# A change to a kernel

A Trainium2 kernel in raw Bass. Each change is traced through the code before it is run; then its result is given, and at the end why.

## The inputs

From the reference program:

~~~python
D_MODEL = 1024
BATCH = 1
SEQ = 512
DEPTH = 2
HEAD_DIM = 64
BLOCK = 128
EPS = 1e-6
NEG = -1e30
A_HEADS = 8
A_KV_HEADS = 2
IDX_HEADS = 8
IDX_DIM = 64
TOPK_MAX = 256
LRU_WIDTH = 512
LRU_BLOCKS = 8
CONV_WIDTH = 4
LRU_C = 8.0
C_HEADS = 8
Q_LORA = 256
KV_LORA = 128
QK_NOPE = 64
QK_ROPE = 32
V_DIM = 64
ROPE_THETA = 10000.0
D_HEADS = 8
D_KV_HEADS = 2
WINDOW = 128
N_BRANCH = 4
BRANCH_WIDTH = 512
N_ALIBI = A_HEADS + D_HEADS
D_FF = 2816
IN_SPLITS = (A_HEADS * HEAD_DIM, A_KV_HEADS * HEAD_DIM, A_KV_HEADS * HEAD_DIM,
             IDX_HEADS * IDX_DIM, IDX_DIM, IDX_HEADS,
             LRU_WIDTH, LRU_WIDTH,
             Q_LORA, KV_LORA + QK_ROPE,
             D_HEADS * HEAD_DIM, D_KV_HEADS * HEAD_DIM, D_KV_HEADS * HEAD_DIM,
             N_BRANCH * D_MODEL)
IN_WIDTH = sum(IN_SPLITS)
kernel_name = "hybrid_gated_dsa_rglru_mla_swa_macaron"
gather_rows = jax.vmap(lambda rows, idx: rows[idx])
~~~

The reference program's inputs, by name, type and shape:

~~~text
x: float32 [1, 512, 1024]
c: float32 [1, 1024]
w_ada: float32 [2, 1024, 9216]
b_ada: float32 [2, 9216]
norm_g: float32 [2, 6, 1024]
ffn1_w_in: float32 [2, 1024, 5632]
ffn1_w_out: float32 [2, 2816, 1024]
w_in: float32 [2, 1024, 7656]
conv_w: float32 [2, 4, 512]
conv_b: float32 [2, 512]
lru_wa: float32 [2, 8, 64, 64]
lru_ba: float32 [2, 512]
lru_wx: float32 [2, 8, 64, 64]
lru_bx: float32 [2, 512]
lru_lambda: float32 [2, 512]
mla_g_q: float32 [2, 256]
mla_g_kv: float32 [2, 128]
mla_w_uq: float32 [2, 256, 768]
mla_w_ukv: float32 [2, 128, 1024]
swa_sinks: float32 [2, 8]
w_branch: float32 [2, 4, 512, 1024]
w_out: float32 [2, 1024, 1024]
ffn2_w_in: float32 [2, 1024, 5632]
ffn2_w_out: float32 [2, 2816, 1024]
~~~

## The kernel

This version passes the check below. Parts that the changes do not touch are left out, as marked.

~~~python
from contextlib import ExitStack
import numpy as np
import concourse.bass as bass
from concourse import mybir
F32 = mybir.dt.float32
F32R = mybir.dt.float32r
ALU = mybir.AluOpType
ACT = mybir.ActivationFunctionType
AX_X = mybir.AxisListType.X
P = 128
DEPTH, D, T, FF = 2, 1024, 512, 2816
KD = D // P
TB = T // P
FT = FF // P
HEADS, HD = 8, 64
NOPE, ROPE = 64, 32
# ... lines 17 to 21 left out
C_SCALE = (NOPE + ROPE) ** -0.5
# ... lines 23 to 26 left out
RING, LEAD = 4, 3
# ... lines 28 to 37 left out
VTOK_BANK = {"D": 7, "A": 3}
# ... lines 39 to 43 left out
S_SLOTS, PT_SLOTS = 4, 3
PARTS = 4
def mixer_schedule():
    def quarters(units):
        for it in units:
# ... lines 49 to 68 left out
    def merge(n):
        for mp in range(KD // 2):
            yield ("gate", n, 2 * mp)
# ... lines 72 to 79 stand in the diff
        if n % 3 == 2:
            yield fill.pop(0)
    rounds = [("topk", b, r) for b in range(1, TB) for r in range(TOPK // 8)]
# ... lines 83 to 110 left out
MIXER = list(mixer_schedule())
# ... lines 112 to 118 left out
U_BANK = {it: c for c, it in enumerate(it for it in MIXER if it[0] in ("in", "gate"))}
# ... lines 120 to 124 left out
        _d += 2
V_USES = _d
FFN_UNITS = 2 * FT + FT
# ... lines 128 to 134 stand in the diff
ADA_GROUPS = KD
PE_ROWS = 2
ADA_ROWS = [[[], [0], [1], [2]], [[3], [4], [5, 6], [7]]]
ADA_LOADS = [[[], [0, 1], [2], [3]], [[4], [5], [6], [7]]]
C_IN = 32
def ada_chunks(l, f):
    return ADA_FFN[f] - (2 if f == 1 and l == DEPTH - 1 else 0)
# ... lines 142 to 144 left out
    def __init__(self, sem, per_layer, start=0):
        self.sem, self.per_layer, self.start = sem, per_layer, start
    def at(self, l, n):
        return l * self.per_layer + (self.start + n)
def trunk_kernel(nc, stream, ada, ada0, pars, par0, cvec, ccol, consts, mixc, lruw, x_in, out):
    with ExitStack() as ctx:
        base = 16512
        marks = {}
        def at(name, shape, dt, where):
            return nc.alloc_sbuf_tensor_at(name, shape, dt, offset=base + where)
        K = 1024
# ... lines 156 to 161 left out
        M0 = 96 * K
# ... lines 163 to 185 left out
        yH = [at(f"y_high{i}", [P, 4, T], F32R, M0 + 16 * K * i) for i in range(2)]
        yL = [at(f"y_low{i}", [P, 4, T], F32R, M0 + 16 * K * i + 8 * K) for i in range(2)]
        qN = at("q_nope", [P, HEADS // 2, T], F32, M0 + 16 * K)
        qR = at("q_rope", [P, HEADS // 4, T], F32, M0 + 24 * K)
# ... lines 190 to 195 stand in the diff
        mixcs = at("mixer_consts", [P, 4 * T + 2 * P], F32, M0 + 48 * K)
        dist, causal, rope_cos, rope_sin = (mixcs[:, i * T:(i + 1) * T] for i in range(4))
        window = mixcs[:, 4 * T:4 * T + 2 * P]
        S0 = M0 + 57 * K
# ... lines 200 to 205 left out
        V0 = M0 + 69 * K
        mL = at("merged_low", [P, KD, T], F32R, V0)
        iq = at("iq", [P, 4, T], F32, V0)
# ... lines 209 to 215 stand in the diff
        av = at("av", [P, T], F32, V0 + 17 * K)
        dq = at("dq", [P, 4, T], F32, V0)
        dk = at("dk", [P, T], F32, M0 + 54 * K)
        dv = at("dv", [P, T], F32, M0 + 52 * K)
# ... lines 220 to 251 left out
        wi = tiny("wi", TB * 8)
# ... lines 253 to 259 left out
        sxe, msx, rsx = wi[:, 28:28 + TB], rsum[:, 0:TB], rsum[:, TB:2 * TB]
        nsink = parv[:, PAR["sink"]:PAR["sink"] + HEADS]
        lruv4 = tiny("lru_vectors", 4 * LRU_T)
        hba, hbx, sp4, nsp4 = (lruv4[:, LRU_T * i:LRU_T * (i + 1)] for i in range(4))
        lt = [skt[:, LRU_T * i:LRU_T * (i + 1)] for i in range(4)]
        assert base + C0 + marks["at"] <= nc.sbuf_usable_end, base + C0 + marks["at"] - nc.sbuf_usable_end
# ... lines 266 to 276 stand in the diff
        silu_col_ready = sig("silu_col_ready", 0)
        start_sq = sig("start_squares", 0)
# ... lines 279 to 299 left out
        ffn_lo = sig("ffn_lo", 2 * FT, 2)
# ... lines 301 to 327 left out
        lru_in = sig("lru_w_in", 16)
        u_evicted = sig("u_evicted", len(U_BANK), 2)
# ... lines 330 to 336 stand in the diff
        wi_psum = sig("wi_psum", 1)
        wi_ready = sig("wi_ready", 1)
        NI = HEADS * (TB - 1)
        dots_ready = sig("dots_ready", NI)
# ... lines 341 to 370 left out
        sp_exp = sig("softplus_exp", 1)
        sp_in = sig("softplus_in", 1)
# ... lines 373 to 398 stand in the diff
            eng.matmul(o, a, rhs_l, start=False, stop=False)
            return eng.matmul(o, b, rhs_h, start=False, stop=last)
        def token_product(eng, o, slot, kt, lhs_h, lhs_l, first, last):
            a, b = wH[:, slot, kt * T:(kt + 1) * T], wL[:, slot, kt * T:(kt + 1) * T]
            eng.matmul(o, lhs_h, a, start=first, stop=False)
            eng.matmul(o, lhs_l, a, start=False, stop=False)
            return eng.matmul(o, lhs_h, b, start=False, stop=last)
# ... lines 406 to 408 left out
        def wait_y(eng, l, n, tb, u_last):
            if tb < TB - 1:
                eng.wait_ge(y_done.sem, y_done.at(l, (TB - 1) * n + tb + 1))
            else:
                wait_unit(eng, l, u_last)
        block = ctx.enter_context(nc.Block())
        @block.sync
        def _(sp):
            sp.dma_start(c_row[:, :], cvec.partition_broadcast(P)).then_inc(consts_in.sem, 16)
            sp.dma_start(parv[:, 0:3 * KD], par0).then_inc(consts_in.sem, 16)
            sp.dma_start(skt[:, 0:KD], ccol).then_inc(consts_in.sem, 16)
            sp.dma_start(ident[:, :], consts[:, 0:P]).then_inc(consts_in.sem, 16)
            for tb in range(TB):
                sp.dma_start(x[:, tb], x_in[:, tb]).then_inc(x_loaded[tb].sem, 16)
            for g in range(KD):
                sp.dma_start(ada_start[:, 2 * g:2 * g + 2], ada0[:, 2 * g:2 * g + 2]).then_inc(ada_start_in[g].sem, 16)
                if g == 0:
                    for u in range(LEAD):
                        sp.dma_start(raw[:, u], stream[u]).then_inc(raw_full[u].sem, 16)
            sp.dma_start(raw[:, LEAD], stream[LEAD]).then_inc(raw_full[LEAD].sem, 16)
# ... lines 429 to 438 stand in the diff
                sp.wait_ge(ada_used.sem, ada_used.at(l, n + s - 1))
                sp.dma_start(ada_raw[:, s % 2], src.rearrange("a b p n -> p (a b n)")).then_inc(
                    ada_full[s % 2].sem, 16)
            sp.wait_ge(silu_ready.sem, 1)
            sp.dma_start(silu_dram, silu_start[0:1, :]).then_inc(silu_saved.sem, 16)
            sp.wait_ge(silu_saved.sem, 16)
            def save_gain(l, n):
                sp.wait_ge(gain_vec.sem, gain_vec.at(l, n + 1))
                sp.dma_start(gain_dram.rearrange("a (k p) -> p (a k)", p=P), vecC[:, :],
                             allow_slow_non_contiguous=True).then_inc(gain_saved.sem, 16)
# ... lines 449 to 454 stand in the diff
            def load_chunk(l, f, i, opened=0):
                c = i + (ADA_OUT + 1) * f
                for half in range(2):
                    for j in range(4):
                        if half or j >= opened:
                            load_unit(l, U_FFN[f] + j + RING, 2 * i + half)
                        for s in ADA_LOADS[half][j]:
                            load_ada(s, ada[bass.ds(l * NADA + c, 1), s:s + 1], l, 8 * c)
            for l in range(DEPTH):
                for f in range(2):
# ... lines 465 to 475 left out
                    for v in range(FT):
# ... lines 477 to 479 left out
                        if v == LEAD + 1:
                            save_gain(l, 2 * f)
                        if v == LEAD + 3:
                            load_gain(l, 2 * f)
                    if f == 0:
                        wait_unit(sp, l, U_FFN[0] + FFN_UNITS - 1)
# ... lines 486 to 491 stand in the diff
                                load_gain(l, 1)
                            if it == ("in", "rg", 0):
                                sp.wait_ge(pv_done.sem, pv_done.at(l, NS // 2))
                                sp.dma_start(lru_w[:, :, :], lruw[bass.ds(l, 1)].rearrange("a p t n -> p (a t) n")
                                             ).then_inc(lru_in.sem, 16)
            for i in range(2 * TB):
                tb, half = i // 2, slice(T * (i % 2), T * (i % 2) + T)
                sp.wait_ge(x_ready.sem, x_ready.at(DEPTH - 1, 2 * TB * 2 + i + 1))
                sp.dma_start(out[:, tb, half], x[:, tb, half]).then_inc(stored.sem, 16)
            sp.wait_ge(stored.sem, 16 * 2 * TB)
# ... lines 502 to 555 left out
        def bank_of(it):
            return bank[{"ckv": 2, "misc": 3}.get(it[1], U_BANK[it] % 2)]
        def evict(s, l, it, dst, scale=1.0):
            wait_unit(s, l, U_OF[it])
            s.activation(dst, bank_of(it)[:, :], ACT.Copy, scale=scale).then_inc(u_evicted.sem, 1)
        def merged_high(s, l, m0):
            for m in (m0, m0 + 1):
                s.wait_ge(merged_ready.sem, merged_ready.at(l, m + 1))
                s.activation(mH[:, m], merged[:, m], ACT.Copy).then_inc(mhi_ready.sem, 1)
# ... lines 565 to 569 left out
        def scalar_mixer(s, l, split_high, squares_0):
            for it in MIXER:
# ... lines 572 to 575 left out
                if kind == "in":
                    name, j = it[1], it[2]
                    if name == "cq":
                        evict(s, l, it, latent[:, j])
                        if j == 1:
                            split_high(s, l, U_OF[it] + LEAD)
                    elif name == "ckv":
                        evict(s, l, it, latent[:, 2])
                    elif name == "misc":
                        for i in range(CN):
                            s.wait_ge(u_evicted.sem, u_evicted.at(l, i + 1))
# ... lines 587 to 597 stand in the diff
                        evict(s, l, it, ak[:, :])
                    elif name == "av":
                        evict(s, l, it, av[:, :])
                    elif name == "dq":
                        evict(s, l, it, dq[:, j], -A_SCALE)
                    elif name == "dk":
                        s.wait_ge(qr_evicted.sem, qr_evicted.at(l, HEADS // 4))
                        s.wait_ge(kr_ready.sem, kr_ready.at(l, 1))
# ... lines 606 to 617 left out
                elif kind == "gate":
# ... lines 619 to 626 left out
                    wait_unit(s, l, U_OF[it])
                    s.activation(gate_t[:, m % 2], bank[U_BANK[it] % 2][:, :], ACT.Tanh, scale=0.5
                                 ).then_inc(u_evicted.sem, 1)
                elif kind == "branch" and it[1] == "B" and it[2] > 0:
                    merged_high(s, l, 2 * it[2] - 2)
                elif kind == "cnorm":
                    for j in range(CN):
                        s.wait_ge(u_ready.sem, u_ready.at(l, j + 1))
# ... lines 635 to 643 stand in the diff
                            s.wait_ge(kv_done.sem, kv_done.at(l, t + 1))
                        else:
                            wait_unit(s, l, U_OF[it])
                        src = bank[4 + t % 4]
                        if t < HEADS // 2:
                            s.activation(kN[:, t], src[:, :], ACT.Copy).then_inc(kv_evicted.sem, 1)
                        else:
                            s.activation(vC[:, t - HEADS // 2], src[:, :], ACT.Copy).then_inc(kv_evicted.sem, 1)
                elif kind == "index":
                    b, h = it[1], it[2]
                    n = HEADS * (b - 1) + h
                    s.wait_ge(dots_ready.sem, dots_ready.at(l, n + 1))
# ... lines 656 to 665 left out
                elif kind == "att":
                    st = it[1]
                    blk = y_block(st)
                    if blk is not None:
                        s.wait_ge(pv_done.sem, pv_done.at(l, HEADS * (blk + 1) // 2))
                        cols = slice(blk % TB * P, (blk % TB + 1) * P)
# ... lines 672 to 860 left out
        def vector_mixer(v, l, diagonal, normalise, gain_build, gains_0):
            for it in MIXER:
# ... lines 863 to 875 left out
                elif kind == "cbcast":
                    v.wait_ge(rs_ready.sem, rs_ready.at(l, 1))
                    diagonal(diag2[:, 0], 0)
                    v.drain()
                    diagonal(diag2[:, 1], TB).then_inc(diag2_ready.sem, 1)
# ... lines 881 to 912 stand in the diff
                    n = HEADS * (b - 1) + h
                    w = P * (b + 1)
# ... lines 915 to 921 left out
                    else:
                        v.scalar_tensor_tensor(pick[b][:, :], relu_sb[:, n % 2, 0:w], wi[:, c:c + 1], pick[b][:, :],
                                               ALU.mult, ALU.add).then_inc(index_added.sem, 1)
# ... lines 925 to 939 left out
                elif kind == "branch":
                    n, mp = it[1], it[2]
                    wait_unit(v, l, U_OF[it])
                    for m in (2 * mp, 2 * mp + 1):
                        gate = gate_t[:, m % 2]
                        v.wait_ge(u_evicted.sem, u_evicted.at(l, U_BANK[("gate", n, m)] + 1))
# ... lines 946 to 1292 left out
        def out_stage(pe, l, n, u0, units, lhs_h, lhs_l, k_ready, banks_1):
            half = units // 2
            def step(q, kt, tb):
# ... lines 1296 to 1302 stand in the diff
                    banks_1()
                slot = unit_ready(pe, l, u0 + q)
                for kt in range(2):
                    if q < half:
                        k_ready(2 * q + kt)
                    for tb in range(TB):
                        mm = step(q, kt, tb)
                mm.then_inc(unit_done[slot].sem, 1)
            if units == 2 * RING:
                banks_1()
            for tb in range(TB):
                for q in range(units - RING, units):
                    slot = unit_ready(pe, l, u0 + q)
                    for kt in range(2):
                        mm = step(q, kt, tb)
                    if tb == TB - 1:
                        mm.then_inc(unit_done[slot].sem, 1)
                if tb < TB - 1:
                    mm.then_inc(y_done.sem, 1)
        def opening(pe, l, n, units):
            def h_block(tb):
                pe.wait_ge(diag_ready.sem, diag_ready.at(l, TB * n + tb + 1))
                for j in range(KD):
                    at = 2 * P * (j % 2) + P * (tb % 2)
                    mm = pe.matmul(bank[4 + j // 2][:, at:at + P], x[:, tb, j * P:(j + 1) * P], diag[:, tb],
                                   start=True, stop=True)
                    if tb % 2 and j % 2:
                        mm.then_inc(tr_ready.sem, 1)
            def products(pair, k):
                cols = slice(2 * P * pair, 2 * P * (pair + 1))
                pe.wait_ge(h_ready.sem, h_ready.at(l, h_at(n) + KD * pair + k + 1))
                for j, slot in enumerate(slots):
                    mm = product(pe, bank[j][:, cols], slot, k * P, slice(0, P), hH[:, k, cols], hL[:, k, cols], k == 0,
                                 k == KD - 1)
                    if pair == 1 and k == KD - 1:
                        mm.then_inc(unit_done[slot].sem, 1)
# ... lines 1339 to 1351 left out
        def first_opening(pe):
# ... lines 1353 to 1363 left out
            def x_tile(j):
                if j >= 4:
                    pe.wait_ge(start_hu.sem, j - 3)
                for tb in range(TB):
                    mm = pe.transpose(bank[4 + j % 4][:, tb * P:(tb + 1) * P], x_start[:, tb, j * P:(j + 1) * P],
                                      ident[:, :])
                mm.then_inc(start_tr.sem, 1)
# ... lines 1371 to 1379 left out
            for k in range(KD):
# ... lines 1381 to 1387 left out
                for j, slot in enumerate(slots):
                    mm = product(pe, bank[j][:, :], slot, k * P, slice(0, P), hH[:, k], hL[:, k], k == 0, k == KD - 1)
                    if k == KD - 1:
                        mm.then_inc(unit_done[slot].sem, 1)
                if PE_ROWS - 1 <= k < KD - 2:
                    fill(1, 3)
        def tensor_mixer(pe, l):
            opening(pe, l, 0, [U_OF[it] for it in MIXER[:LEAD]])
            for it in MIXER[LEAD:]:
                if it[0] == "part":
                    part, it = it[2], it[1]
                    steps = range(part * KD // PARTS, (part + 1) * KD // PARTS)
                else:
                    steps = range((PARTS - 1) * KD // PARTS if it in PARTED else 0, KD)
# ... lines 1402 to 1408 stand in the diff
                        if it[1] != "misc":
                            pe.wait_ge(u_evicted.sem, u_evicted.at(l, c - 1))
                    for k in steps:
                        mm = product(pe, bank_of(it)[:, :], slot, k * P, slice(0, P), hH[:, k], hL[:, k], k == 0,
                                     k == KD - 1)
                    if last:
                        mm.then_inc(unit_done[slot].sem, 1)
                elif kind == "cstats":
                    for j in range(CN):
                        col = 8 if j == 2 else 0
                        pe.wait_ge(sq_ready.sem, sq_ready.at(l, j + 1))
                        for tb in range(TB):
                            mm = pe.matmul(bank[7][:, col + tb:col + tb + 1], latent_sq[j][:, tb * P:(tb + 1) * P],
                                           ones[:, 0:1], start=j == 0 and tb == 0, stop=True, skip_group_check=True)
                        mm.then_inc(sq_used.sem, 1)
                elif kind == "cbcast":
                    pe.wait_ge(diag2_ready.sem, diag2_ready.at(l, 1))
                    for i in range(2):
                        mm = pe.matmul(bank[5 + i][:, :], ones[:, :], diag2[:, i].rearrange("p t n -> p (t n)"),
                                       start=True, stop=True)
                    mm.then_inc(bc_ready.sem, 1)
                elif kind == "uq":
# ... lines 1431 to 1452 stand in the diff
                        if t < HEADS // 2:
                            mm = product(pe, o[:, :], slot, P * t, slice(0, P), yH[0][:, 2], yL[0][:, 2],
                                         True, True)
                        else:
                            tb = slice((t - HEADS // 2) * P, (t - HEADS // 2 + 1) * P)
# ... lines 1458 to 1460 left out
                            mm = pe.matmul(o[:, :], yH[0][:, 2, tb], vl, start=False, stop=True)
                        mm.then_inc(kv_done.sem if t < 7 else unit_done[slot].sem, 1)
                elif kind == "wi":
                    pe.wait_ge(u_evicted.sem, u_evicted.at(l, U_BANK[("in", "misc", 0)] + 1))
                    for tb in range(TB):
                        mm = pe.transpose(bank[3][:, tb * P:(tb + 1) * P], misc[:, tb * P:(tb + 1) * P], ident[:, :])
                    mm.then_inc(wi_psum.sem, 1)
                elif kind == "index":
# ... lines 1469 to 1475 stand in the diff
                        pe.wait_ge(wi_ready.sem, wi_ready.at(l, 1))
                    if n >= 4 and n % 2 == 0:
                        pe.wait_ge(relu_ready.sem, relu_ready.at(l, n - 2))
# ... lines 1479 to 1485 stand in the diff
                    pe.wait_ge(u_evicted.sem, u_evicted.at(l, U_BANK[("in", {"A": "av", "D": "dv"}[br], 0)] + 1))
                    pe.wait_ge(u_evicted.sem, u_evicted.at(l, U_BANK[("in", "ckv", 0)] + 1))
                    if br == "A":
                        pe.wait_ge(shifted.sem, shifted.at(l, STEPS))
                    for tb in range(TB):
                        mm = pe.transpose(bank[VTOK_BANK[br]][:, tb * P:(tb + 1) * P], src[:, tb * P:(tb + 1) * P], ident[:, :])
                    mm.then_inc(vt_psum.sem, 1)
# ... lines 1493 to 1495 left out
                    latent_scores(pe, l, it[1])
                elif kind == "pv":
# ... lines 1498 to 1504 stand in the diff
                    if mp == 0 and first:
                        if n == "B":
# ... lines 1507 to 1511 left out
                    for step in steps:
# ... lines 1513 to 1516 left out
                        mm = product(pe, bank[2 + use % 2][:, :], slot, step * P, slice(0, P), yH[i][:, k], yL[i][:, k],
                                     k == 0, k == 3)
                    if last:
                        mm.then_inc(unit_done[slot].sem, 1)
# ... lines 1521 to 1530 left out
                elif kind == "out" and it[1] == 0:
# ... lines 1532 to 1535 left out
                    def banks_1():
                        pe.wait_ge(v_evicted.sem, v_evicted.at(l, V_USES))
                        pe.wait_ge(u_evicted.sem, u_evicted.at(l, len(U_BANK)))
# ... lines 1539 to 1541 left out
        def latent_scores(pe, l, g):
# ... lines 1543 to 1547 left out
            for i in range(4):
                rows = slice(64 * (i % 2), 64 * (i % 2) + 64)
                pe.matmul(score_bank(g + i)[:, 0:P * nk], qN[rows, (h + i) // 2, q], kN[rows, (h + i) // 2, kk],
                          start=True, stop=False)
            for i in range(4):
                rows = slice(32 * i, 32 * i + 32)
                pe.matmul(score_bank(g + i)[:, 0:P * nk], qR[rows, h // 4, q], kR[rows, kk], start=False,
                          stop=True).then_inc(scores_ready.sem, 1)
        def tensor_attention(pe, l, st):
            if st < NS:
                g = st
                br, b, h, k0, nk = keys(g)
# ... lines 1560 to 1565 stand in the diff
                    pe.wait_ge(u_evicted.sem, u_evicted.at(l, U_BANK[("in", "ak", 0)] + 1))
                q = slice(b * P, (b + 1) * P)
                kk = slice(k0 * P, (k0 + nk) * P)
                if br != "C" and g % 2 == 0:
                    pe.wait_ge(shifted.sem, shifted.at(l, g))
                    qq, kx = (aq, ak) if br == "A" else (dq, dk)
                    for i in range(2):
                        rows = slice(64 * i, 64 * i + 64)
                        pe.matmul(bank[4 + (g + i) % 2][:, 0:P * nk], qq[rows, h, q], kx[rows, kk], start=True,
                                  stop=True).then_inc(scores_ready.sem, 1)
            if TR_LAG <= st < NS + TR_LAG:
# ... lines 1577 to 1581 left out
                for i in range(nk):
                    mm = pe.transpose(bank[6][:, i * P:(i + 1) * P], s_sb[:, g % S_SLOTS, i * P:(i + 1) * P],
                                      ident[:, :])
                mm.then_inc(pt_ready.sem, 1)
        def tensor_values(pe, l, st):
# ... lines 1587 to 1589 left out
            if pair == 0 and g > 1:
                pe.wait_ge(ylo_ready.sem, ylo_ready.at(l, g // HEADS))
            if g % STEPS == 1:
                pe.wait_ge(vt_ready.sem, vt_ready.at(l, max(1, g // STEPS)))
            for i in range(keys(g)[4]):
                for e in range(2):
# ... lines 1596 to 1598 left out
                    mm = pe.matmul(bank[7][HD * e:HD * e + HD, pair * P:(pair + 1) * P], vv,
                                   pt_sb[(g - 1 + e) % PT_SLOTS][:, i * P:(i + 1) * P], start=i == 0,
                                   stop=i == nk - 1)
            mm.then_inc(pv_done.sem, 1)
        @block.tensor
        def _(pe):
# ... lines 1605 to 1609 left out
            for l in range(DEPTH):
                for f in range(2):
                    u0 = U_FFN[f]
                    def turn(i, units=range(4)):
                        for j in units:
# ... lines 1615 to 1617 left out
                            for k in range(KD):
                                mm = product(pe, bank[j][:, :], slot, k * P, slice(0, P), hH[:, k], hL[:, k], k == 0,
                                             k == KD - 1)
                            mm.then_inc(unit_done[slot].sem, 1)
# ... lines 1622 to 1640 left out
def _mixer_units(w_in, w_uq, w_ukv, w_branch, w_out):
    splits = {}
    at = 0
    for name, n in (("a_q", 512), ("a_k", 128), ("a_v", 128), ("i_q", 512), ("i_k", 64), ("i_w", 8), ("r_x", 512),
                    ("r_g", 512), ("c_q", 256), ("c_kv", 160), ("d_q", 512), ("d_k", 128), ("d_v", 128),
                    ("gates", 4096)):
# ... lines 1647 to 1661 stand in the diff
               "rx": "r_x", "rg": "r_g"}[name]]
        return o + P * j + r(P)
    branch_at = {n: i for i, n in enumerate("ABCD")}
    out = []
    for it in MIX_UNITS:
# ... lines 1667 to 1670 left out
        elif it[0] == "out":
            half, j = it[1] // (KD // 2), it[1] % (KD // 2)
            out.append(w_out.reshape(KD // 2, 2, P, 2, D // 2)[j, :, :, half].transpose(1, 0, 2).reshape(1, P, -1))
        elif it[0] == "branch":
            w = w_branch[branch_at[it[1]]]
            if it[1] in "AD":
                w = w[np.concatenate([pairs(0, j) for j in range(4)])]
            out.append(np.concatenate([_tile(w, P * (2 * it[2] + m) + r(P)) for m in range(2)], axis=2))
# ... lines 1679 to 1686 stand in the diff
                                          np.concatenate([P * h + 64 + r(64) for h in range(HEADS)])]))
    return out
def _feature_major(a):
    return np.ascontiguousarray(a).reshape(-1, P).T
def _constants():
    q = np.arange(P)[:, None]
# ... lines 1693 to 1697 left out
    half = ROPE // 2
# ... lines 1699 to 1701 left out
    rope_cos = np.tile(np.concatenate([cos, cos]), (4, 1))
    rope_sin = np.tile(np.concatenate([-sin, sin]), (4, 1))
    mixc = np.concatenate([dist, causal, rope_cos, rope_sin, window], axis=1)
    return np.concatenate([np.eye(P), np.ones((P, P))], axis=1).astype(np.float32), mixc.astype(np.float32)
def kernel(**inputs):
# ... lines 1707 to 1747 left out
    args = [nc.dram_tensor(k, v.shape, F32, kind="ExternalInput").ap() for k, v in arrays.items()]
    args.append(nc.dram_tensor("out", (P, TB, D), F32, kind="ExternalOutput").ap())
# ... lines 1750 to 1753 left out
~~~

## The check

Each version is built for the chip and then run in the instruction-level simulator with its race detector on. The run must end, and the outputs must be finite and agree with the reference within bounds. A version can fail by a data race, a semaphore race, a deadlock, NaN or inf, wrong values, a read of memory that it has not written, or a refusal by the build. The simulator fills memory that was never written with NaN and refuses most reads of bytes that still belong to an earlier tile. The race detector takes semaphore waits and drains, with what follows from them, as order. Queue order serves between TensorE's matmuls and transposes, except in the row-tile case below; on another engine it does not order a compute instruction's write after an earlier compute instruction's read, whatever the distance. It also counts as data races, when nothing orders them, two engines on one PSUM bank and 32-partition quadrant, reads included; two matmuls from different row tiles of one tiling mode into one bank and quadrant; and two Pool instructions in which different Q7 cores both read or both write the same 16 partitions, the cores being counted from each operand's start partition. A wait on an engine's compute instruction covers its earlier compute instructions. Most reads of SBUF or PSUM bytes last written under another tensor's name are refused, padding included.

## Change 1, to the kernel above

~~~diff
--- before.py
+++ after.py
@@ -72,8 +72,8 @@
             yield ("gate", n, 2 * mp + 1)
             yield ("branch", n, mp)
     yield from [("in", "cq", 0), ("in", "cq", 1), ("in", "ckv", 0), ("in", "misc", 0), ("cstats",), ("in", "iq", 0),
-                ("cbcast",), ("in", "iq", 1), ("cnorm",), ("in", "iq", 2), ("uq", 0), ("in", "iq", 3), ("uq", 1),
-                ("in", "ik", 0), ("krope",), ("ukv",), ("wi",)]
+                ("cbcast",), ("in", "iq", 1), ("cnorm",), ("in", "iq", 2), ("uq", 0), ("krope",), ("in", "iq", 3),
+                ("qrope", 0), ("uq", 1), ("ukv",), ("qrope", 1), ("wi",)]
     fill = list(quarters([("in", "dk", 0), ("in", "dv", 0)]))
     for n in range(HEADS * (TB - 1)):
         yield ("index", n // HEADS + 1, n % HEADS)
@@ -128,7 +128,6 @@
 U_FFN = (0, FFN_UNITS + len(MIX_UNITS))
 U_MIX = FFN_UNITS
 UNITS = 2 * FFN_UNITS + len(MIX_UNITS)
-assert UNITS % RING == 0
 U_OF = {it: U_MIX + i for i, it in enumerate(MIX_UNITS)}
 ADA_FFN = (5, 3)
 ADA_OUT = ADA_FFN[0]
@@ -190,6 +189,8 @@
         kR = at("k_rope", [P, T], F32, M0 + 28 * K)
         kN = at("k_nope", [P, HEADS // 2, T], F32, M0 + 40 * K)
         vC = at("v_mla", [P, TB, T], F32, X0)
+        q_raw = at("q_rope_raw", [P, T], F32, M0 + 30 * K)
+        q_swap = at("q_rope_swapped", [P, T], F32, M0 + 38 * K)
         latent = at("latent", [P, 3, T], F32, M0 + 32 * K)
         merged = at("merged", [P, KD, T], F32, M0 + 32 * K)
         mH = at("merged_high", [P, KD, T], F32R, M0)
@@ -209,7 +210,7 @@
         ik = at("ik", [P, T], F32, V0 + 8 * K)
         pick = {b: at(f"pick{b}", [P, P * (b + 1)], F32, V0 + 10 * K + 64 + 4 * P * [0, 0, 2, 5][b]) for b in range(1, TB)}
         misc = at("misc", [P, T], F32, V0 + 15 * K)
-        rope_tmp = at("rope_tmp", [P, T], F32, V0 + 17 * K)
+        k_swap = at("k_rope_swapped", [P, T], F32, V0 + 17 * K)
         aq = at("aq", [P, 4, T], F32, Z0)
         ak = at("ak", [P, T], F32, V0 + 8 * K + 64)
         v_tok = {"D": at("v_tok_d", [P, TB, P], F32, V0 + 15 * K), "A": at("v_tok_a", [P, TB, P], F32, M0 + 52 * K)}
@@ -266,11 +267,10 @@
         bank = [ctx.enter_context(nc.psum_tensor(f"bank{i}", [P, T], F32)) for i in range(8)]
         def sig(name, per_layer, start=0):
             return Signal(ctx.enter_context(nc.semaphore(name)), per_layer, start)
-        per_slot = UNITS // RING
-        raw_full = [sig(f"raw_full{i}", 16 * per_slot) for i in range(RING)]
-        hi_ready = [sig(f"hi_ready{i}", per_slot) for i in range(RING)]
-        lo_ready = [sig(f"lo_ready{i}", per_slot, 1) for i in range(RING)]
-        unit_done = [sig(f"unit_done{i}", per_slot, 1) for i in range(RING)]
+        raw_full = [sig(f"raw_full{i}", 0) for i in range(RING)]
+        hi_ready = [sig(f"hi_ready{i}", 0) for i in range(RING)]
+        lo_ready = [sig(f"lo_ready{i}", 0, 1) for i in range(RING)]
+        unit_done = [sig(f"unit_done{i}", 0, 1) for i in range(RING)]
         consts_in = sig("consts_in", 0)
         x_loaded = [sig(f"x_loaded{i}", 0) for i in range(TB)]
         late_in = sig("late_consts_in", 0)
@@ -330,7 +330,10 @@
         v_evicted = sig("v_evicted", V_USES, 2)
         qn_evicted = sig("q_nope_evicted", HEADS // 2)
         qr_evicted = sig("q_rope_evicted", HEADS // 4)
-        uq_done = sig("uq_done", HEADS - 2)
+        uq_done = sig("uq_done", 4)
+        q_raw_ready = sig("q_rope_raw_ready", 2)
+        q_swapped = sig("q_rope_swapped", 2 * 16 * 8)
+        k_swapped = sig("k_rope_swapped", 16 * 2)
         kv_done = sig("kv_done", 7)
         kv_evicted = sig("kv_evicted", 8)
         kr_ready = sig("k_rope_ready", 1)
@@ -373,26 +376,24 @@
         lru_params = sig("lru_params", 1)
         stored = sig("stored", 0)
         def use_of(l, u):
-            if u >= UNITS:
-                l, u = l + 1, u - UNITS
-            return l, u % RING, u // RING
+            return (l * UNITS + u) % RING, (l * UNITS + u) // RING
         def split_high(eng, l, u, i=0):
-            l, slot, n = use_of(l, u)
-            eng.wait_ge(raw_full[slot].sem, raw_full[slot].at(l, 16 * (n + i + 1)))
-            eng.wait_ge(unit_done[slot].sem, unit_done[slot].at(l, n + i))
+            slot, n = use_of(l, u)
+            eng.wait_ge(raw_full[slot].sem, raw_full[slot].at(0, 16 * (n + i + 1)))
+            eng.wait_ge(unit_done[slot].sem, unit_done[slot].at(0, n + i))
             eng.activation(wH[:, slot], raw[:, slot], ACT.Copy).then_inc(hi_ready[slot].sem, 1)
         def split_low(eng, l, u, i=0):
-            l, slot, n = use_of(l, u)
-            eng.wait_ge(hi_ready[slot].sem, hi_ready[slot].at(l, n + i + 1))
+            slot, n = use_of(l, u)
+            eng.wait_ge(hi_ready[slot].sem, hi_ready[slot].at(0, n + i + 1))
             eng.tensor_tensor(wL[:, slot], raw[:, slot], wH[:, slot].bitcast(F32), ALU.subtract
                               ).then_inc(lo_ready[slot].sem, 1)
         def unit_ready(eng, l, u, i=0):
-            l, slot, n = use_of(l, u)
-            eng.wait_ge(lo_ready[slot].sem, lo_ready[slot].at(l, n + i + 1))
+            slot, n = use_of(l, u)
+            eng.wait_ge(lo_ready[slot].sem, lo_ready[slot].at(0, n + i + 1))
             return slot
         def wait_unit(eng, l, u, i=0):
-            l, slot, n = use_of(l, u)
-            eng.wait_ge(unit_done[slot].sem, unit_done[slot].at(l, n + i + 1))
+            slot, n = use_of(l, u)
+            eng.wait_ge(unit_done[slot].sem, unit_done[slot].at(0, n + i + 1))
         def product(eng, o, slot, col, rows, rhs_h, rhs_l, first, last):
             a, b = wH[rows, slot, col:col + P], wL[rows, slot, col:col + P]
             eng.matmul(o, a, rhs_h, start=first, stop=False)
@@ -429,10 +430,10 @@
             sp.dma_start(ones[:, :], consts[:, P:2 * P]).then_inc(late_in.sem, 16)
             sp.dma_start(all_par[:, :, :], pars).then_inc(late_in.sem, 16)
             def load_unit(l, u, i=0):
-                ll, slot, n = use_of(l, u)
-                if ll == DEPTH:
+                slot, n = use_of(l, u)
+                if l * UNITS + u >= DEPTH * UNITS:
                     return
-                sp.wait_ge(lo_ready[slot].sem, lo_ready[slot].at(ll, n + i))
+                sp.wait_ge(lo_ready[slot].sem, lo_ready[slot].at(0, n + i))
                 src = stream[bass.ds(l * UNITS + u + RING * i, 1)]
                 sp.dma_start(raw[:, slot], src.rearrange("a p n -> p (a n)")).then_inc(raw_full[slot].sem, 16)
             def load_ada(s, src, l, n):
@@ -449,6 +450,12 @@
             def load_gain(l, n):
                 sp.wait_ge(gain_saved.sem, gain_saved.at(l, 16 * (n + 1)))
                 sp.dma_start(gain[:, :], gain_dram.partition_broadcast(P)).then_inc(gain_ready.sem, 16)
+            def swap_queries(l, u):
+                sp.wait_ge(q_raw_ready.sem, q_raw_ready.at(l, u + 1))
+                half = ROPE // 2
+                for i in range(8):
+                    sp.dma_start(q_swap[half * i:half * i + half, :], q_raw[half * (i ^ 1):half * (i ^ 1) + half, :]
+                                 ).then_inc(q_swapped.sem, 16)
             def load_silu(l, f):
                 sp.wait_ge(ada_free.sem, ada_free.at(l, f + 1))
                 sp.dma_start(silu_c[:, :], silu_dram.partition_broadcast(P)).then_inc(silu_in.sem, 16)
@@ -486,6 +493,13 @@
                         sp.dma_start(mixcs[:, :], mixc).then_inc(mixc_in.sem, 16)
                         for it in MIX_UNITS:
                             load_unit(l, U_OF[it] + RING)
+                            if U_OF[it] == U_OF[("in", "misc", 0)] + LEAD:
+                                sp.wait_ge(u_evicted.sem, u_evicted.at(l, U_BANK[("in", "misc", 0)] + 1))
+                                sp.dma_start(k_swap[64:80, :], misc[80:96, :]).then_inc(k_swapped.sem, 16)
+                                sp.dma_start(k_swap[80:96, :], misc[64:80, :]).then_inc(k_swapped.sem, 16)
+                            for u in range(2):
+                                if U_OF[it] == U_OF[("uq", u)] + LEAD:
+                                    swap_queries(l, u)
                             if U_OF[it] == U_OF[("gate", "B", 0)] + LEAD + 1:
                                 save_gain(l, 1)
                             if U_OF[it] == U_OF[("gate", "B", 0)] + LEAD + 3:
@@ -587,11 +601,11 @@
                             s.activation(latent_sq[i], latent[:, i], ACT.Square).then_inc(sq_ready.sem, 1)
                         split_high(s, l, U_OF[it] + LEAD - 1)
                         split_high(s, l, U_OF[it] + LEAD)
+                        wait_unit(s, l, U_OF[it])
+                        s.activation(ik[64:128, :], bank_of(it)[0:64, :], ACT.Copy)
                         evict(s, l, it, misc[:, :])
                     elif name == "iq":
                         evict(s, l, it, iq[:, j])
-                    elif name == "ik":
-                        evict(s, l, it, ik[:, :])
                     elif name == "aq":
                         evict(s, l, it, aq[:, j], -A_SCALE)
                     elif name == "ak":
@@ -635,9 +649,14 @@
                         s.activation(yH[0][:, j], tu[:, j % 2], ACT.Copy).then_inc(hh_ready.sem, 1)
                 elif kind == "uq":
                     for i in range(2):
-                        s.wait_ge(uq_done.sem, uq_done.at(l, 3 * it[1] + i + 1))
+                        s.wait_ge(uq_done.sem, uq_done.at(l, 2 * it[1] + i + 1))
                         s.activation(qN[:, 2 * it[1] + i], bank[4 + i][:, :], ACT.Copy, scale=-C_SCALE
                                      ).then_inc(qn_evicted.sem, 1)
+                    wait_unit(s, l, U_OF[it])
+                    if it[1] == 1:
+                        s.wait_ge(qr_evicted.sem, qr_evicted.at(l, 1))
+                    s.activation(q_raw[:, :], bank[6 + it[1]][:, :], ACT.Copy, scale=-C_SCALE
+                                 ).then_inc(q_raw_ready.sem, 1)
                 elif kind == "ukv":
                     for t in range(8):
                         if t < 7:
@@ -881,32 +900,31 @@
                 elif kind == "cnorm":
                     v.wait_ge(bc_ready.sem, bc_ready.at(l, 1))
                     normalise(l)
-                elif kind == "uq":
+                elif kind == "qrope":
+                    u = it[1]
+                    v.wait_ge(q_raw_ready.sem, q_raw_ready.at(l, u + 1))
+                    v.tensor_tensor(qR[:, u], q_raw[:, :], rope_cos, ALU.mult)
+                    v.wait_ge(q_swapped.sem, q_swapped.at(l, 16 * 8 * (u + 1)))
+                    v.tensor_tensor(q_swap[:, :], q_swap[:, :], rope_sin, ALU.mult)
+                    v.drain()
+                    v.tensor_tensor(qR[:, u], qR[:, u], q_swap[:, :], ALU.add).then_inc(qr_evicted.sem, 1)
+                    v.drain()
+                elif kind == "krope":
+                    v.drain()
                     v.wait_ge(mixc_in.sem, mixc_in.at(l, 16))
-                    u = it[1]
-                    v.wait_ge(uq_done.sem, uq_done.at(l, 3 * u + 3))
-                    v.scalar_tensor_tensor(qR[:, u], bank[6][:, :], -C_SCALE, rope_cos, ALU.mult, ALU.mult)
-                    wait_unit(v, l, U_OF[it])
-                    v.scalar_tensor_tensor(rope_tmp[:, :], bank[7][:, :], -C_SCALE, rope_sin, ALU.mult, ALU.mult)
-                    v.drain()
-                    v.tensor_tensor(qR[:, u], qR[:, u], rope_tmp[:, :], ALU.add).then_inc(qr_evicted.sem, 1)
-                    v.drain()
-                elif kind == "krope":
-                    v.drain()
                     v.wait_ge(u_evicted.sem, u_evicted.at(l, U_BANK[("in", "misc", 0)] + 1))
-                    v.tensor_tensor(rope_tmp[64:96, :], misc[64:96, :], rope_cos[64:96, :], ALU.mult)
-                    v.tensor_tensor(rope_tmp[96:128, :], misc[96:128, :], rope_sin[96:128, :], ALU.mult)
-                    v.drain()
-                    v.tensor_copy(kR[64:96, :], rope_tmp[96:128, :])
+                    v.tensor_tensor(kR[64:96, :], misc[64:96, :], rope_cos[64:96, :], ALU.mult)
+                    v.wait_ge(k_swapped.sem, k_swapped.at(l, 16 * 2))
+                    v.tensor_tensor(k_swap[64:96, :], k_swap[64:96, :], rope_sin[64:96, :], ALU.mult)
                     v.drain()
                     for quad in (0, 1, 3):
-                        v.tensor_tensor(kR[32 * quad:32 * quad + 32, :], rope_tmp[64:96, :], kR[64:96, :], ALU.add)
-                    v.drain()
-                    v.tensor_tensor(kR[64:96, :], rope_tmp[64:96, :], kR[64:96, :], ALU.add).then_inc(kr_ready.sem, 1)
+                        v.tensor_tensor(kR[32 * quad:32 * quad + 32, :], k_swap[64:96, :], kR[64:96, :], ALU.add)
+                    v.drain()
+                    v.tensor_tensor(kR[64:96, :], k_swap[64:96, :], kR[64:96, :], ALU.add).then_inc(kr_ready.sem, 1)
                 elif kind == "wi":
                     v.wait_ge(wi_psum.sem, wi_psum.at(l, 1))
                     v.tensor_copy(wi[:, :].rearrange("p (t h) -> p t h", t=TB),
-                                  bank[3][:, :].rearrange("p (t n) -> p t n", t=TB)[:, :, 0:8]).then_inc(wi_ready.sem, 1)
+                                  bank[3][:, :].rearrange("p (t n) -> p t n", t=TB)[:, :, 96:104]).then_inc(wi_ready.sem, 1)
                     v.drain()
                 elif kind == "index":
                     b, h = it[1], it[2]
@@ -1296,7 +1314,7 @@
                 a, j = q // half, q % half
                 k = 2 * j + kt
                 cols = slice(tb * P, (tb + 1) * P)
-                return token_product(pe, bank[4 - 4 * a + tb][:, :], (u0 + q) % RING, kt, lhs_h[:, k, cols],
+                return token_product(pe, bank[4 - 4 * a + tb][:, :], use_of(l, u0 + q)[0], kt, lhs_h[:, k, cols],
                                      lhs_l[:, k, cols], k == 0, k == units - 1)
             for q in range(units - RING):
                 if q == half:
@@ -1402,7 +1420,7 @@
                 first, last = steps[0] == 0, steps[-1] == KD - 1
                 kind = it[0]
                 if kind in ("in", "gate"):
-                    slot = U_OF[it] % RING
+                    slot = use_of(l, U_OF[it])[0]
                     c = U_BANK[it]
                     if first:
                         unit_ready(pe, l, U_OF[it])
@@ -1431,22 +1449,20 @@
                     slot = unit_ready(pe, l, U_OF[it])
                     if it[1] == 0:
                         pe.wait_ge(h_ready.sem, h_ready.at(l, H_C + CN))
-                    for i in range(4):
+                    for i in range(3):
                         if it[1] == 1 and i < 2:
                             pe.wait_ge(qn_evicted.sem, qn_evicted.at(l, i + 1))
-                        elif it[1] == 1:
-                            pe.wait_ge(qr_evicted.sem, qr_evicted.at(l, 1))
                         for k in range(2):
-                            mm = product(pe, bank[4 + i][:, :], slot, (2 * i + k) * P, slice(0, P), yH[0][:, k],
+                            mm = product(pe, bank[4 + i if i < 2 else 6 + it[1]][:, :], slot, (2 * i + k) * P, slice(0, P), yH[0][:, k],
                                          yL[0][:, k], k == 0, k == 1)
-                        mm.then_inc(uq_done.sem if i < 3 else unit_done[slot].sem, 1)
+                        mm.then_inc(uq_done.sem if i < 2 else unit_done[slot].sem, 1)
                 elif kind == "ukv":
                     slot = unit_ready(pe, l, U_OF[it])
                     for t in range(8):
                         if t < 2:
                             pe.wait_ge(qn_evicted.sem, qn_evicted.at(l, 2 + t + 1))
                         elif t < 4:
-                            pe.wait_ge(qr_evicted.sem, qr_evicted.at(l, 2))
+                            pe.wait_ge(q_raw_ready.sem, q_raw_ready.at(l, t - 1))
                         else:
                             pe.wait_ge(kv_evicted.sem, kv_evicted.at(l, t - 3))
                         o = bank[4 + t % 4]
@@ -1469,7 +1485,7 @@
                     b, h = it[1], it[2]
                     n = HEADS * (b - 1) + h
                     if n == 0:
-                        pe.wait_ge(u_evicted.sem, u_evicted.at(l, U_BANK[("in", "ik", 0)] + 1))
+                        pe.wait_ge(u_evicted.sem, u_evicted.at(l, U_BANK[("in", "iq", 3)] + 1))
                         pe.wait_ge(kv_evicted.sem, kv_evicted.at(l, 6))
                     if n == 2:
                         pe.wait_ge(kv_evicted.sem, kv_evicted.at(l, 8))
@@ -1479,7 +1495,7 @@
                     for i in range(2 if n % 2 == 0 else 0):
                         rows = slice(64 * i, 64 * i + 64)
                         pe.matmul(bank[4 + (n + i) % 4][:, 0:P * (b + 1)], iq[rows, h // 2, b * P:(b + 1) * P],
-                                  ik[rows, 0:P * (b + 1)], start=True, stop=True).then_inc(dots_ready.sem, 1)
+                                  (misc, ik)[i][rows, 0:P * (b + 1)], start=True, stop=True).then_inc(dots_ready.sem, 1)
                 elif kind == "vtok":
                     br = it[1]
                     src = {"A": av, "D": dv}[br]
@@ -1498,7 +1514,7 @@
                     tensor_values(pe, l, it[1])
                 elif kind == "branch":
                     n, mp = it[1], it[2]
-                    slot = U_OF[it] % RING
+                    slot = use_of(l, U_OF[it])[0]
                     if first:
                         unit_ready(pe, l, U_OF[it])
                     i = Y_OF[n]
@@ -1560,6 +1576,7 @@
                 if g == 0:
                     pe.wait_ge(relu_ready.sem, relu_ready.at(l, NI))
                     pe.wait_ge(kr_ready.sem, kr_ready.at(l, 1))
+                    pe.wait_ge(qr_evicted.sem, qr_evicted.at(l, 2))
                 elif g == STEPS:
                     pe.wait_ge(u_evicted.sem, u_evicted.at(l, U_BANK[("in", "dq", 3)] + 1))
                 elif g == 2 * STEPS:
@@ -1647,15 +1664,12 @@
         splits[name] = at
         at += n
     r = np.arange
-    swapped = np.r_[ROPE // 2:ROPE, 0:ROPE // 2]
     pairs = lambda o, j: np.r_[o + 64 * j + r(64), o + 64 * (j + 4) + r(64)]
     def cols(name, j):
         s = splits
         if name == "misc":
             kr = s["c_kv"] + P
-            return np.r_[np.tile(s["i_w"] + r(8), 8), kr + r(ROPE), kr + swapped]
-        if name == "ik":
-            return np.tile(s["i_k"] + r(64), 2)
+            return np.r_[s["i_k"] + r(64), kr + r(ROPE), np.tile(s["i_w"] + r(8), 4)]
         if name in ("aq", "dq"):
             return pairs(s[name[0] + "_q"], j)
         o = s[{"cq": "c_q", "ckv": "c_kv", "iq": "i_q", "ak": "a_k", "av": "a_v", "dk": "d_k", "dv": "d_v",
@@ -1679,8 +1693,8 @@
         elif it[0] == "uq":
             heads = [96 * (4 * it[1] + i) for i in range(4)]
             groups = [np.concatenate([h + r(NOPE) for h in heads[0:2]]), np.concatenate([h + r(NOPE) for h in heads[2:4]]),
-                      np.concatenate([h + NOPE + r(ROPE) for h in heads]),
-                      np.concatenate([h + NOPE + swapped for h in heads])]
+                      np.concatenate([h + NOPE + r(ROPE) for h in heads])]
+            groups.append(groups[-1])
             out.append(np.concatenate([_tile(w_uq, g) for g in groups], axis=2))
         else:
             out.append(_tile(w_ukv, np.r_[np.concatenate([P * h + r(64) for h in range(HEADS)]),
~~~

### Trace

1. The hunks in order.
   - Schedule: unit `("in","ik",0)` goes; `krope` moves up; `("qrope",0/1)` are new.
   - `UNITS % RING` assertion dropped.
   - New `q_raw` (M0+30K), `q_swap` (M0+38K); `rope_tmp` becomes `k_swap` (V0+17K).
   - Four slot semaphores get per_layer 0; `uq_done` 4 per layer; new `q_raw_ready`, `q_swapped`, `k_swapped`.
   - `use_of` and its helpers count over both layers.
   - SP: `load_unit` guard, `swap_queries`, two `k_swap` DMAs.
   - ScalarE: copy of bank 3 into `ik[64:128]`; `q_raw` eviction.
   - VectorE: `qrope`, `krope`, `wi` columns 96:104.
   - TensorE: slots by `use_of`, three `uq` groups, `ukv` waits, `index` operands, `qr_evicted` in attention.
   - Host: packing of misc and uq.

2. Ring arithmetic. One unit fewer makes UNITS 3 mod 4, so layer 1's unit 0 lands in slot 3. `use_of` returns `(l*UNITS+u) % 4` and `// 4`; every printed helper uses `.at(0, n+...)` with per_layer 0, leaving `start + n`. Slot 0's first use has n=0; its later uses continue globally over the boundary. `load_unit` adds `RING*i` to the source and i to n, which agree. Its guard `l*UNITS+u >= DEPTH*UNITS` equals the old `ll == DEPTH`. The three printed uses of `% RING` on units are changed; line 1314 also. The FFN lines 1615-1617 are left out. The printed ring code closes.

3. Bank parity. U_BANK is now cq0 0, cq1 1, ckv 2, misc 3, iq0..iq3 4..7, dk 8. Unit c waits for c-1 evictions, thus for c-2 itself. dk in bank 0 waits for 7, covering iq2 (c=6, bank 0). From dk on, where the parity shifts, nothing depends on absolute parity in the printed lines.

4. misc. Rows are 0-63 i_k, 64-95 k rope, 96-127 i_w four times: 64+32+32=128. `wi` transposes misc and takes columns 96:104 of each 128, the first copy of i_w. Index head i=0 uses `misc` rows 0-63, i=1 uses `ik` rows 64-127. The ScalarE copy moves partitions 0-63 to 64-127 after `wait_unit`, and precedes misc's eviction. Index 0 waits for iq3's eviction (8), later on ScalarE, so both writes are covered. `ik` rows 0-63 are never read.

5. Does something overwrite misc while index still reads it? misc is V0+15K to 17K; pick3 ends at V0+10K+64+2.5K+2K, below 15K. `v_tok["D"]` shares misc's bytes. Its source dv is completed by the last fill quarter: 24 index items yield 8 fills, four for dk and four for dv, the eighth after index 23. The vtok transposes wait for dv's eviction and stand after index on TensorE, and MATMULs complete in program order by the Trainium skill's tensor page. `vt_psum` therefore covers the index reads. `ak` overlaps `ik`, but ScalarE evicts it after taking the index results through `dots_ready`.

6. k rope. SP issues the swaps at unit position 6 (misc 3 + LEAD), after misc's eviction. DMA 1 fills `k_swap` 64-79 from misc 80-95, DMA 2 fills 80-95 from 64-79. VectorE waits 32, the full count of both, which is what the DMA page demands. `kR[64:96] = misc*cos`, `k_swap *= sin`, drain, add into quads 0, 1, 3, drain, add into quad 2. Both inputs start in quadrant 2 each time. av reuses V0+17K, but ScalarE's dk eviction, ahead of av, waits for `kr_ready`. Whether another temporary lies at V0+17K during normalisation is in left-out lines.

7. q rope. Addresses: latent ends at M0+38K, `q_swap` fills 38-40K, kN starts at 40K; kR ends at 30K and `q_raw` fills 30-32K. yL[1] and merged overlap them under later or previous-layer use, separated by the mixer's chain. Trip u=0: ScalarE writes `q_raw` from bank 6 and increments; SP runs 8 DMAs of 16 rows, `i ^ 1` exchanging halves; VectorE waits 128. Trip u=1: ScalarE waits `qr_evicted` 1 before rewriting `q_raw`, and that increment follows the wait for all 8 DMAs and the cosine product. SP's second swap waits `q_raw_ready` 2, so it also follows the add that read `q_swap`. Then VectorE waits 256. The drain separates products from the add. Signs match: rope_sin is `[-sin, sin]`.

8. PSUM. uq 0 writes 4, 5, 6; uq 1 writes 4, 5, 7. Banks 4 and 5 wait `qn_evicted` 1, 2. Bank 7's cstats columns were consumed before `rs_ready`, ahead of cbcast. ukv t=2 (bank 6) waits `q_raw_ready` 1, t=3 (bank 7) waits 2: `t - 1`. `uq_done` is awaited at 1, 2 then 3, 4, with two increments per unit, so the per-layer 4 agrees. Weight group 3 is padding, unread.

9. Does SP's blocking wait close a cycle? Positions: uq0 7, iq3 8, uq1 9, ukv 10, dk 11, dv 12. Swap 0 sits at position 10, after a wait on the low split of ukv. Lines 863-875 are left out; with splits LEAD ahead, as ScalarE's printed calls are, that split belongs to VectorE's uq0 item, before krope and qrope 0. Units up to 14 are by then loaded, and splits through qrope 0 reach 11. Swap 1 at position 12 waits split 12, at uq1; qrope 1 follows ukv, which splits 13, loaded at position 9. ukv on TensorE needs `q_raw_ready` 2, ScalarE needs `qr_evicted` 1, VectorE needs swap 0, and SP needs only ScalarE's uq 0. No cycle.

10. Removed waits. ukv formerly waited `qr_evicted` 2, protecting qR's readers; attention g=0 now waits it beside `kr_ready`. dk overwrites rope_sin and still waits `qr_evicted` 2 and `kr_ready`; dv over rope_cos follows it. The mixc wait moved to krope, before every rope product.

11. No printed line fails. The riskiest new access is the second swap's DMA into `q_swap`, closed by ScalarE's `qr_evicted` wait before `q_raw_ready` 2. Residual risk is a hidden overlap at V0+17K or M0+30K/38K, or a hidden slot use. The forecast is a pass.

Verdict before the run: it passes the check (chance of passing: 77 in 100).

### Result

The version passed the check. It also gave the right result on a Trainium2 chip.

## Why change 1 passed

A near version failed with a data race:

~~~text
RaceCondition: Single-core race (core 0)
READ(w_high_53) without proper synchronization with prior op WRITE(w_high_53) which is Activation instruction #964, but this READ is only synchronized with Activation instructions through #962.
Prior Instruction I-4051 : ACT Activation wait:S[unit_done0]>=R[Activation_tmp_4045] out=[dt.float32r@w_high_53_set:[[4096, 128], [1, 1024]]] in=[dt.float32@w_raw_52_set:[[4096, 128], [1, 1024]], 0, 1, 0] func=ActivationFunctionType.Copy  update:S[hi_ready0]++1
[cut]
~~~

From that version to this one:

~~~diff
--- before.py
+++ after.py
@@ -1315,5 +1315,5 @@
                 k = 2 * j + kt
                 cols = slice(tb * P, (tb + 1) * P)
-                return token_product(pe, bank[4 - 4 * a + tb][:, :], (u0 + q) % RING, kt, lhs_h[:, k, cols],
+                return token_product(pe, bank[4 - 4 * a + tb][:, :], use_of(l, u0 + q)[0], kt, lhs_h[:, k, cols],
                                      lhs_l[:, k, cols], k == 0, k == units - 1)
             for q in range(units - RING):
@@ -1421,5 +1421,5 @@
                 kind = it[0]
                 if kind in ("in", "gate"):
-                    slot = U_OF[it] % RING
+                    slot = use_of(l, U_OF[it])[0]
                     c = U_BANK[it]
                     if first:
@@ -1515,5 +1515,5 @@
                 elif kind == "branch":
                     n, mp = it[1], it[2]
-                    slot = U_OF[it] % RING
+                    slot = use_of(l, U_OF[it])[0]
                     if first:
                         unit_ready(pe, l, U_OF[it])
~~~

The easiest place to break was the weight ring. Removing `("in", "ik", 0)` drops one unit, so UNITS becomes 3 mod 4 and layer 1's unit u sits in slot (u + 3) % 4. Loads, splits and waits take the slot from `use_of`, now `(l * UNITS + u) % RING`. Three TensorE places compute their own slot and must agree with it; here they use `use_of(l, ...)[0]`.

In the near version those three places kept `% RING` on a layer-local index. In layer 1 that names the slot of unit u + 1, while `unit_ready` waits on `lo_ready` of unit u's own slot. TensorE then reads weights whose split nothing has ordered before it. The message fits: a READ of `w_high_53` is synchronized with Activation through #962, but the prior WRITE is #964, with `unit_done0` and `hi_ready0`, so slot 0.

The reading instruction is cut. It is likely `token_product` in `out_stage`, the earliest of the three in layer 1. The same lines were safe in the kernel before the change because `assert UNITS % RING == 0` made both formulas equal.

The deciding rule is the code's slot arithmetic; the message shows the unordered pair. The near version was not run on the chip; it would multiply by the wrong unit's weights.

The trace in hindsight. The forecast was right. Step 2 decided it: UNITS is 3 mod 4, layer 1 starts in slot 3, and the printed slot uses go through `use_of`. One slip there: "line 1314 also" adds a fourth place, while the three changed uses, in `out_stage`, `in`/`gate` and `branch`, already include `out_stage`. The other recounted positions, banks, bytes and semaphore values hold. Steps 2, 6 and 9 leaned on left-out lines: the FFN turn, temporaries near V0+17K, and VectorE's split order. The pass settles those doubts for this version, including the SP wait cycle.

To carry over. When a change to the unit count makes it no longer a multiple of the ring length, check that every consumer's own slot expression uses the same cross-layer index as the loads, splits and waits.
